# A change to a kernel

A Trainium2 kernel in Tile. Each change is traced through the code before it is run; then its result is given, and at the end why.

## The inputs

From the reference program:

~~~python
D_MODEL = 1024
BATCH = 1
SEQ = 1024
DEPTH = 1
GRID_W = 64
CTX_LEN = 256
N_MIXERS = 2
CONV_WIDTH = 3
GLA_HEADS = 4
GLA_DK_TOT = D_MODEL // 2
GLA_DV_TOT = D_MODEL
GLA_DK = GLA_DK_TOT // GLA_HEADS
GLA_DV = GLA_DV_TOT // GLA_HEADS
GLA_GATE_RANK = 16
GLA_TAU = 16.0
GLA_CHUNK = 64
D_FF = -(-8 * D_MODEL // (3 * 256)) * 256
N_ADA = 6
EPS = 1e-6
kernel_name = "hybrid_conv_gla_diffusion_trunk"
_drawn_inputs = setup_inputs
def setup_inputs(seed: int = 0) -> dict:
    key = jax.random.key(seed)
    ks = jax.random.split(key, 24)
    n_conv = (DEPTH + N_MIXERS - 1) // N_MIXERS
    n_gla = DEPTH // N_MIXERS
    nrm = lambda k, shape, s: jax.random.normal(k, shape, jnp.float32) * s
    d = D_MODEL
    return {
        "x": nrm(ks[0], (BATCH, SEQ, d), 1.0),
        "c": nrm(ks[1], (BATCH, d), 1.0),
        "ctx": nrm(ks[2], (BATCH, CTX_LEN, d), 1.0),
        "c_ctx": nrm(ks[3], (d,), 1.0),
        "ada_w": nrm(ks[4], (DEPTH, d, N_ADA * d), 0.5 * d ** -0.5),
        "ada_b": nrm(ks[5], (DEPTH, N_ADA * d), 0.01),
        "norm1_g": 1.0 + nrm(ks[6], (DEPTH, d), 0.02),
        "norm2_g": 1.0 + nrm(ks[7], (DEPTH, d), 0.02),
        "conv_w_in": nrm(ks[8], (n_conv, d, 3 * d), d ** -0.5),
        "conv_w": nrm(ks[9], (n_conv, CONV_WIDTH, d), CONV_WIDTH ** -0.5),
        "conv_w_out": nrm(ks[10], (n_conv, d, d), d ** -0.5),
        "gla_w_in": nrm(ks[11], (n_gla, d, 2 * GLA_DK_TOT + 2 * GLA_DV_TOT), d ** -0.5),
        "gla_b_r": nrm(ks[12], (n_gla, GLA_DV_TOT), 0.01),
        "gla_w_a1": nrm(ks[13], (n_gla, 2, d, GLA_GATE_RANK), d ** -0.5),
        "gla_w_a2": nrm(ks[14], (n_gla, 2, GLA_GATE_RANK, GLA_DK_TOT), GLA_GATE_RANK ** -0.5),
        "gla_b_a": nrm(ks[15], (n_gla, 2, GLA_DK_TOT), 0.01),
        "gla_norm_g": 1.0 + nrm(ks[16], (n_gla, GLA_DV), 0.02),
        "gla_w_out": nrm(ks[17], (n_gla, GLA_DV_TOT, d), GLA_DV_TOT ** -0.5),
        "ffn_w_in": nrm(ks[18], (DEPTH, d, 2 * D_FF), d ** -0.5),
        "ffn_w_out": nrm(ks[19], (DEPTH, D_FF, d), D_FF ** -0.5),
        "final_g": 1.0 + nrm(ks[20], (d,), 0.02),
    }
def setup_inputs(seed=0):
    import zlib
    import numpy as np
    out = dict(_drawn_inputs(seed))
    spreads = {}
    factors = {'ada_b': 3.418, 'norm1_g': 4.455, 'norm2_g': 34.029, 'final_g': 8.688}
    for name, (base, spread) in spreads.items():
        noise = np.random.default_rng([zlib.crc32(name.encode()), seed]).standard_normal(out[name].shape)
        drawn = base * np.exp(spread * noise) if base else spread * noise
        out[name] = __import__('jax').numpy.asarray(drawn.astype(out[name].dtype))
    for name, factor in factors.items():
        out[name] = (out[name] * factor).astype(out[name].dtype)
    return out
~~~

## The kernel

This version passes the check below.

~~~python
import itertools
from contextlib import ExitStack, nullcontext
import concourse.bass as bass
import concourse.tile as tile
from concourse import mybir
from concourse.masks import make_identity
from concourse._compat import with_exitstack
F32 = mybir.dt.float32
F32R = mybir.dt.float32r
AF = mybir.ActivationFunctionType
ALU = mybir.AluOpType
ENG = mybir.EngineType
P = 128
H = 512
GRID_W = 64
EPS = 1e-6
TERMS = ((0, 0), (0, 1), (1, 0))
@with_exitstack
def trunk_kernel(ctx: ExitStack, tc: tile.TileContext, x, c, ada_w, ada_b, norm1_g, norm2_g,
                 conv_w_in, conv_w, conv_w_out, ffn_w_in, ffn_w_out, final_g, out):
    nc = tc.nc
    x, out = x[0], out[0]
    T, D = x.shape
    KD = D // P
    KH = KD // 2
    NT = T // P
    TH = H // P
    FF = ffn_w_out.shape[1]
    NF = FF // P
    FH = NF // 2
    ada_w = ada_w[0]
    conv_w_in, conv_w_out, conv_w = conv_w_in[0], conv_w_out[0], conv_w[0]
    ffn_w_in, ffn_w_out = ffn_w_in[0], ffn_w_out[0]
    cst = ctx.enter_context(tc.tile_pool(name="cst", bufs=1))
    sb = ctx.enter_context(tc.tile_pool(name="sb", bufs=1))
    dram = ctx.enter_context(tc.tile_pool(name="dram", bufs=1, space=bass.MemoryType.DRAM))
    psp = ctx.enter_context(tc.tile_pool(name="psp", bufs=8, space=bass.MemoryType.PSUM))
    def f(ap):
        return ap.bitcast(F32)
    def t_s(name, shape, dt=F32):
        return sb.tile(shape, dt, name=name, tag="s", bufs=32)
    def t_sr(name, shape):
        return t_s(name, shape, F32R)
    def t_wop(name, shape):
        return sb.tile(shape, F32R, name=name, tag="wop", bufs=8)
    def t_wraw(name, shape):
        return sb.tile(shape, F32, name=name, tag="wraw", bufs=5)
    def t4(name, shape=None):
        return sb.tile(shape or [P, D], F32, name=name, tag="t4", bufs=3)
    def t2(name, shape=None):
        return sb.tile(shape or [P, H], F32, name=name, tag="t2", bufs=6)
    def tiny(name):
        return sb.tile([P, 1], F32, name=name, tag="tiny", bufs=8)
    def bank(name):
        return psp.tile([P, H], F32, name=name, tag="ps")
    def sub(o, a, b):
        return nc.vector.tensor_tensor(o, a, b, op=ALU.subtract)
    def add(o, a, b):
        return nc.vector.tensor_tensor(o, a, b, op=ALU.add)
    def mul(o, a, b):
        return nc.vector.tensor_tensor(o, a, b, op=ALU.mult)
    def split(hi, lo, raw):
        nc.scalar.copy(hi, raw)
        sub(lo, raw, f(hi))
    def in_order(*engines):
        return tc.manual_schedule(engines=set(engines))
    ident = cst.tile([P, P], F32, name="ident")
    ones = cst.tile([P, 1], F32, name="ones")
    mhalf = cst.tile([P, 1], F32, name="mhalf")
    def rows_of(name, vectors):
        rows = t2(name)[:, :P]
        nc.vector.memset(rows, 0.0)
        for r, queue, v in vectors:
            v = v.rearrange("o (k p) -> (o k) p", p=P)
            queue.dma_start(rows[r:r + v.shape[0], :], v)
        return rows
    def columns_of(name, n, rows):
        ps = bank(f"{name}_ps")
        nc.tensor.transpose(ps[:, :P], rows, ident)
        cols = cst.tile([P, n], F32, name=name)
        nc.vector.tensor_copy(cols, ps[:, :n])
        return cols
    R_C, R_G1, R_AB, R_G2, R_CW = 0, KD, 2 * KD, 0, KD
    rows1 = rows_of("rows1", ((R_C, nc.scalar, c), (R_AB, nc.scalar, ada_b), (R_G1, nc.gpsimd, norm1_g)))
    make_identity(nc, ident)
    nc.gpsimd.memset(ones, 1.0)
    nc.gpsimd.memset(mhalf, -0.5)
    rows2 = rows_of("rows2", ((R_G2, nc.gpsimd, norm2_g), (R_CW, nc.gpsimd, conv_w)))
    nc.scalar.activation(rows1[:KD, :], rows1[:KD, :], AF.Silu)
    cols = columns_of("cols", 8 * KD, rows1)
    cs, g1c, ab = cols[:, R_C:R_C + KD], cols[:, R_G1:R_G1 + KD], cols[:, R_AB:]
    ab1 = cst.tile([P, 6 * KD], F32, name="ab1")
    nc.vector.tensor_scalar(ab1, ab, 1.0, None, op0=ALU.add)
    aw = ada_w.rearrange("(k p) (j d) -> p k j d", p=P, j=6)
    class Ada:
        def __init__(self, j0, nj, d0, w, tiles, direct=0, accs=1):
            self.j0, self.d0, self.w = j0, d0, w
            self.name = f"ada{j0}_{d0}"
            self.acc = [t2(f"{self.name}_acc{i}", [P, nj, w]) for i in range(accs)]
            kk = D // (nj * w)
            self.rows = []
            for k0 in range(0, KD, kk):
                raw = next(tiles)(f"{self.name}_w{k0}", [P, kk, nj, w])
                for j in range(nj):
                    self.last_load = nc.sync.dma_start(raw[:, :, j, :], aw[:, k0:k0 + kk, j0 + j, d0:d0 + w]).ins
                self.rows += [raw[:, i] for i in range(kk)]
            self.done, self.upto = 0, KD - direct
        def sums(self, n=KD):
            for k in range(self.done, min(self.done + n, self.upto)):
                acc, by = self.acc[k % len(self.acc)], cs[:, k:k + 1]
                if k < len(self.acc):
                    nc.vector.tensor_scalar(acc, self.rows[k], by, None, op0=ALU.mult)
                else:
                    nc.vector.scalar_tensor_tensor(acc, self.rows[k], by, acc, op0=ALU.mult, op1=ALU.add)
                self.done = k + 1
        def total(self):
            self.ps = []
            for i in range(self.w // P):
                ps = bank(f"{self.name}_ps{i}")
                for j in range(2):
                    parts = [(self.rows[k], cs[:, k:k + 1]) for k in range(self.upto, KD)] + [(acc, ones) for acc in self.acc]
                    for n, (rows, by) in enumerate(parts):
                        nc.tensor.matmul(ps[:, j:j + 1], lhsT=rows[:, j, i * P:(i + 1) * P], rhs=by,
                                         start=n == 0, stop=n == len(parts) - 1)
                self.ps.append(ps)
        def columns(self, g, scale, shift):
            for i, ps in enumerate(self.ps):
                k, j0 = self.d0 // P + i, self.j0
                nc.vector.tensor_scalar(scale[:, k:k + 1], ps[:, 1:2], ab1[:, (j0 + 1) * KD + k:(j0 + 1) * KD + k + 1],
                                        g[:, k:k + 1], op0=ALU.add, op1=ALU.mult)
                nc.vector.tensor_scalar(shift[:, k:k + 1], ps[:, 0:1], ab[:, j0 * KD + k:j0 * KD + k + 1], None, op0=ALU.add)
        def row(self, to):
            ps = bank(f"{self.name}_ps")
            nc.tensor.matmul(ps[0:1, :], lhsT=ones, rhs=self.acc[0][:, 0, :], start=True, stop=True)
            b = t2(f"{self.name}_b")
            nc.gpsimd.dma_start(b[0:1, :], ada_b[0:1, self.j0 * D + self.d0:self.j0 * D + self.d0 + self.w])
            add(b[0:1, :], ps[0:1, :], b[0:1, :])
            nc.gpsimd.dma_start(to[:, self.d0:self.d0 + self.w], b[0:1, :])
    scale1, shift1, scale2, shift2 = [cst.tile([P, KD], F32, name=n) for n in ("scale1", "shift1", "scale2", "shift2")]
    def rstd_of(sums, name):
        ms = tiny(f"{name}_ms")
        nc.gpsimd.tensor_scalar(ms, sums, 1.0 / D, EPS, op0=ALU.mult, op1=ALU.add)
        r = tiny(f"{name}_r")
        nc.gpsimd.tensor_tensor(r, ms, mhalf, op=ALU.pow)
        return r
    QUARTER = {(0, 0): "11", (0, 1): "12", (1, 0): "21", (1, 1): "22"}
    A = {}
    def a_tiles(name, kp):
        A[name, kp] = [t_sr(f"A{name}{s}{kp}", [P, 2, H]) for s in "hl"]
        return A[name, kp]
    def operand(name, kp, raw):
        split(*a_tiles(name, kp), raw)
    xT = [[t_s(f"xT{h}_{kp}", [P, 2, H]) for kp in range(KH)] for h in range(2)]
    class Tokens:
        def __init__(self, t):
            self.t, self.h, self.i, self.ps = t, t // TH, t % TH, {}
            self.x = t_s(f"x{t}", [P, D])
            nc.sync.dma_start(self.x, x[t * P:(t + 1) * P, :])
        def squares(self):
            self.ss = tiny(f"x{self.t}_ss")
            nc.scalar.activation(xT[1][self.i].rearrange("p k t -> p (k t)"), self.x, AF.Square, accum_out=self.ss)
        def rstd(self):
            self.r = rstd_of(self.ss, f"x{self.t}")
        def scale(self):
            if self.h == 0:
                nc.vector.tensor_scalar(self.x, self.x, self.r, None, op0=ALU.mult)
            else:
                nc.scalar.mul(self.x, self.x, self.r)
        def transposes(self, g):
            self.ps[g] = bank(f"xT{self.t}_{g}")
            for i in range(4):
                k = 4 * g + i
                nc.tensor.transpose(self.ps[g][:, i * P:(i + 1) * P], self.x[:, k * P:(k + 1) * P], ident)
        def copies(self, g, vector=(False, False)):
            for kp, vector in zip((2 * g, 2 * g + 1), vector):
                o = xT[self.h][kp][:, :, self.i * P:(self.i + 1) * P]
                src = self.ps[g][:, (kp % 2) * 2 * P:(kp % 2 + 1) * 2 * P].rearrange("p (k t) -> p k t", k=2)
                if vector:
                    nc.vector.tensor_copy(o, src)
                else:
                    nc.scalar.copy(o, src)
    def h_of(k, h):
        hi, lo = A[QUARTER[h, k // KH], k % KH // 2]
        return hi[:, k % 2, :], lo[:, k % 2, :]
    def modulate1(k, h):
        o = xT[h][k // 2][:, k % 2, :]
        nc.scalar.activation(o, o, AF.Identity, scale=scale1[:, k:k + 1], bias=shift1[:, k:k + 1])
        nc.scalar.copy(h_of(k, h)[0], o)
    def low1(k, h):
        hi, lo = h_of(k, h)
        sub(lo, xT[h][k // 2][:, k % 2, :], f(hi))
    C0 = 2
    JS = (2, 1, 0)
    for h in range(1):
        for kp in range(2):
            a_tiles("11", kp), a_tiles("12", kp)
    w0, w0raw, ps0 = [None] * KD, [None] * KD, {}
    def load0(k):
        w0raw[k] = t_wraw(f"w0r_{k}", [P, 3, C0 * P])
        nc.sync.dma_start(w0raw[k], conv_w_in[k * P:(k + 1) * P, :].rearrange("p (j n) -> p j n", j=3)[:, :, :C0 * P])
    def high0(k):
        w0[k] = [(t_sr if k % 2 else t_wop)(f"w0{s}_{k}", [P, 3, C0 * P]) for s in "hl"]
        nc.scalar.copy(w0[k][0], w0raw[k])
    def low0(k):
        sub(w0[k][1], w0raw[k], f(w0[k][0]))
    def term0(k, h, cts=range(C0)):
        for ct in cts:
            for j in JS:
                if k == 0:
                    ps0[ct, j, h] = bank(f"u{ct}_{j}_{h}")
                for i, (wi, hi) in enumerate(TERMS):
                    mm = nc.tensor.matmul(ps0[ct, j, h], lhsT=w0[k][wi][:, j, ct * P:(ct + 1) * P], rhs=h_of(k, h)[hi],
                                          start=(k == 0 and i == 0), stop=(k == KD - 1 and i == 2))
        return mm.ins
    vd = dram.tile([KD, P, T], F32, name="vd")
    def convolve(ct, u, cv):
        cw = [cwc[:, t * KD + ct:t * KD + ct + 1] for t in range(3)]
        nc.scalar.mul(cv, u, cw[1])
        u3 = u.rearrange("p (r w) -> p r w", w=GRID_W)
        cv3 = cv.rearrange("p (r w) -> p r w", w=GRID_W)
        nc.vector.scalar_tensor_tensor(cv3[:, :, 1:], u3[:, :, :-1], cw[0], cv3[:, :, 1:], op0=ALU.mult, op1=ALU.add)
        nc.vector.scalar_tensor_tensor(cv3[:, :, :-1], u3[:, :, 1:], cw[2], cv3[:, :, :-1], op0=ALU.mult, op1=ALU.add)
    def mixed0(ct, h):
        u, cv = [t2(f"{n}{ct}_{h}") for n in ("u", "cv")]
        nc.scalar.copy(u, ps0[ct, 2, h])
        mul(u, ps0[ct, 1, h], u)
        convolve(ct, u, cv)
        mul(cv, ps0[ct, 0, h], cv)
        nc.gpsimd.dma_start(vd[ct, :, h * H:(h + 1) * H], cv)
    class Pair:
        PLAN = {"P1": ("X", "11"), "P6": ("X", "S2"), "P7": ("X", "S3"), "P4": ("X", "22"), "P2": ("Y", "12"),
                "P5": ("Z", "S1"), "P3": ("Z", "S4")}
        def __init__(self, name, columns, tile=t_wop):
            self.name, self.w, self.banks, self.raw = name, {}, {}, []
            for j, src in enumerate(columns):
                raw = t_wraw(f"wr_{name}_{j}", [P, KD, P])
                self.last_load = nc.sync.dma_start(raw, src.rearrange("(k p) n -> p k n", p=P)).ins
                self.raw.append(raw)
            self.weight("P1", self.raw[0][:, :KH, :], tile)
            self.weight("P2", self.raw[0][:, KH:, :], tile)
        def weight(self, pname, raw, tile=t_wop):
            w = self.w[pname] = tile(f"B{pname}_{self.name}", [P, 2, KH, P])
            split(w[:, 0], w[:, 1], raw)
        def weights(self, tile=t_wop):
            (b11, b21), (b12, b22) = [(raw[:, :KH, :], raw[:, KH:, :]) for raw in self.raw]
            sub(b11, b12, b11)
            self.weight("P5", b11, tile)
            self.weight("P3", b22)
            sub(b12, b22, b12)
            sub(b22, b22, b11)
            self.weight("P6", b22, tile)
            self.weight("P7", b12, tile)
            sub(b21, b21, b22)
            self.weight("P4", b21, tile)
        def products(self, *names):
            for name in names:
                into, aname = self.PLAN[name]
                first = into not in self.banks
                if first:
                    self.banks[into] = bank(f"{into}_{self.name}")
                ps, w = self.banks[into], self.w[name]
                for kp in range(2):
                    for kk in range(2):
                        for i, (wi, hi) in enumerate(TERMS):
                            mm = nc.tensor.matmul(ps, lhsT=w[:, wi, 2 * kp + kk, :], rhs=A[aname, kp][hi][:, kk, :],
                                                  start=(first and kp == 0 and kk == 0 and i == 0),
                                                  stop=(kp == 1 and kk == 1 and i == 2),
                                                  skip_group_check=not first)
                self.last_mm = mm.ins
                self.after(name, ps)
        def after(self, name, ps):
            if name == "P1":
                self.e = t4(f"e_{self.name}")
                self.p1, self.u2 = self.e[:, :H], self.e[:, H:]
                nc.scalar.copy(self.p1, ps)
            elif name == "P6":
                nc.scalar.copy(self.u2, ps)
            elif name == "P7":
                self.u3 = t2(f"u3_{self.name}")
                nc.scalar.copy(self.u3, ps)
                self.c22(self.banks["Z"], self.u3)
            elif name == "P2":
                self.c11(ps, self.p1)
            elif name == "P4":
                self.c21(ps)
            elif name == "P3":
                self.c12(ps, self.u2)
                self.finish()
        def finish(self):
            pass
    def in_turn(pairs, between=None):
        prev = None
        for p in itertools.chain(pairs, [None]):
            started = p is not None and "X" in p.banks
            if p is not None:
                if started and "P6" not in p.w:
                    p.weights()
                p.products("P6" if started else "P1")
            if prev is not None:
                prev.products("P4", "P3")
                if between:
                    between(prev)
            if p is not None:
                if "P6" not in p.w:
                    p.weights()
                if "Y" not in p.banks:
                    p.products("P2")
                if not started:
                    p.products("P6")
                p.products("P5", "P7")
            prev = p
    class Mix(Pair):
        def __init__(self, ct, j, prev):
            self.ct, self.j, self.prev = ct, j, prev
            self.o = prev.o if prev else {}
            super().__init__(f"m{ct}_{j}", [conv_w_in[:, j * D + (ct + i) * P:j * D + (ct + i + 1) * P] for i in range(2)],
                             t_sr if ct == C0 and j > 0 else t_wop)
        def to(self, i, h):
            if self.j == 2 and i not in self.o:
                self.o[i] = t_s(f"u{self.ct + i}", [P, 2, H])
            return self.o[i][:, h, :]
        def c11(self, ps, p1):
            if self.j == 2:
                add(self.to(0, 0), ps, p1)
            else:
                add(p1, ps, p1)
                mul(self.to(0, 0), self.to(0, 0), p1)
        def c21(self, ps):
            if self.j == 2:
                nc.scalar.copy(self.to(0, 1), ps)
            else:
                mul(self.to(0, 1), ps, self.to(0, 1))
        def c22(self, ps, u3):
            if self.j == 2:
                add(self.to(1, 1), ps, u3)
            else:
                add(u3, ps, u3)
                mul(self.to(1, 1), self.to(1, 1), u3)
        def c12(self, ps, u2):
            if self.j == 2:
                add(self.to(1, 0), ps, u2)
            else:
                add(u2, ps, u2)
                mul(self.to(1, 0), self.to(1, 0), u2)
        def finish(self):
            if self.j == 1:
                for i in range(2):
                    cv = t_s(f"cv{self.ct + i}", [P, 2, H])
                    convolve(self.ct + i, self.o[i].rearrange("p h t -> p (h t)"), cv.rearrange("p h t -> p (h t)"))
                    self.o[i] = cv
            elif self.j == 0:
                for i in range(2):
                    nc.gpsimd.dma_start(vd[self.ct + i].rearrange("p (h t) -> p h t", h=2), self.o[i])
    def operands(raw):
        s1 = [t_wraw(f"S1_{kp}", [P, 2, H]) for kp in range(2)]
        for kp in range(2):
            add(s1[kp], raw[1][kp], raw[1][kp + 2])
            operand("S1", kp, s1[kp])
        yield
        for kp in range(2):
            sub(raw[1][kp], raw[0][kp], raw[1][kp])
            sub(raw[0][kp], s1[kp], raw[0][kp])
            operand("S2", kp, raw[0][kp])
        yield
        for kp in range(2):
            operand("S3", kp, raw[1][kp])
        yield
        for kp in range(2):
            sub(raw[0][kp + 2], raw[0][kp + 2], raw[0][kp])
            operand("S4", kp, raw[0][kp + 2])
        yield
    def mixes():
        for ct in range(C0, KD, 2):
            p = None
            for j in JS:
                p = Mix(ct, j, p)
                yield p
    with in_order(ENG.SP, ENG.DVE, ENG.Activation, ENG.PE):
        xs = [Tokens(t) for t in range(TH)]
        pieces = []
        for k, n, direct, tiles in ((0, 1, 2, (t_s, t_s)), (1, 1, 0, (t_s, t_s)), (2, 1, 1, (t4, t4)), (3, 1, 1, (t4, t_wraw)),
                                    (4, 2, 1, (t_s,) * 4), (6, 2, 1, (t4, t4, t4, t_wraw))):
            pieces.append((k, n, direct, iter(tiles)))
        started = {}
        def start(i):
            k, n, direct, tiles = pieces[i]
            p = Ada(0, 2, k * P, n * P, tiles, direct, 2)
            p.ks = range(k, k + n)
            for kk in p.ks:
                load0(kk)
                started[kk] = p
        def columns(k):
            started[k].total()
            started[k].columns(g1c, scale1, shift1)
        start(0), start(1)
        p = started[0]
        for i in range(TH):
            xs[i].squares()
            xs[i].rstd()
        for i in range(TH):
            if i == TH - 1:
                p.sums(3)
            xs[i].scale()
            for g in range(2):
                xs[i].transposes(g)
                if i < TH - 1:
                    xs[i].copies(g)
        p.sums()
        high0(0)
        for g in range(2):
            xs[-1].copies(g, (g == 1, True))
        columns(0)
        modulate1(0, 0)
        high0(1)
        low0(0)
        started[1].sums(2)
        low1(0, 0)
        started[1].sums()
        nxt = 2
        mix = mixes()
        for k in range(KD):
            if nxt < len(pieces):
                start(nxt)
                nxt += 1
            if k == 1:
                cols2 = columns_of("cols2", 4 * KD, rows2)
                g2c, cwc = cols2[:, R_G2:R_G2 + KD], cols2[:, R_CW:]
            if k + 1 == KD:
                term0(k, 0)
                break
            q = started[k + 1]
            r = started.get(q.ks[-1] + 1)
            n = KD // len(q.ks)
            term0(k, 0, (0,))
            if r:
                r.sums(n // 2)
            if k + 1 == q.ks[0]:
                columns(k + 1)
            term0(k, 0, (1,))
            modulate1(k + 1, 0)
            if k + 2 < KD:
                high0(k + 2)
            low0(k + 1)
            if r:
                r.sums(n // 4)
            low1(k + 1, 0)
            if r:
                r.sums(n // 4)
            if k == 5:
                xs = [Tokens(TH + i) for i in range(TH)]
                for i in range(TH):
                    xs[i].squares()
                    xs[i].rstd()
            if k == 6:
                for i in range(TH):
                    xs[i].scale()
                two = [next(mix) for _ in range(2)]
        mixed0(0, 0)
        for m in two:
            m.products("P1")
        mixed0(1, 0)
        for i in range(TH):
            for g in range(2):
                xs[i].transposes(g)
                xs[i].copies(g, (False, g == 1))
        for m in two:
            m.products("P2")
    for kp in range(2):
        a_tiles("21", kp), a_tiles("22", kp)
    for k in range(KD):
        modulate1(k, 1)
        low1(k, 1)
        term0(k, 1)
    ops = operands(xT)
    next(ops)
    for ct in range(C0):
        mixed0(ct, 1)
    for _ in ops:
        pass
    g_rows = [dram.tile([1, D], F32, name=f"g{n}_row") for n in (1, 2)]
    pieces = [(2, 1, 0, H), (2, 1, H, H)] + [(3, 2, d0, 2 * P) for d0 in range(0, D, 2 * P)]
    pending = []
    small = itertools.cycle([t_wraw])
    def finish_piece(p=None):
        a = pending.pop(0)
        with tc.issue_after(p.last_mm) if p else nullcontext():
            if a.j0 == 3:
                a.total()
                a.columns(g2c, scale2, shift2)
            else:
                a.row(g_rows[a.j0 == 5])
    def start_piece(p):
        with tc.issue_after(p.last_load):
            a = Ada(*pieces.pop(0), small)
        a.sums()
        pending.append(a)
    def between_mixes(p):
        if pending and p.j == 2:
            finish_piece(p)
        if pending and p.j == 0:
            finish_piece(p)
        if pieces and p.j != 1:
            start_piece(p)
    in_turn(itertools.chain(two, mix), between_mixes)
    wo = []
    for k in range(KD):
        raw = t_wraw(f"wor_{k}", [P, D])
        nc.sync.dma_start(raw, conv_w_out[k * P:(k + 1) * P, :])
        wo.append([t_sr(f"wo{s}_{k}", [P, D]) for s in "hl"])
        split(*wo[k], raw)
    g1 = t_wraw("g1", [P, D])
    nc.gpsimd.dma_start(g1, g_rows[0].broadcast_to([P, D]))
    x1d = dram.tile([T, D], F32, name="x1d")
    h2 = [[None] * KH, [None] * KH]
    def h2_of(t, xn):
        h, ts = t // TH, slice((t % TH) * P, (t % TH + 1) * P)
        for g in range(2):
            ps2 = bank(f"x1T{t}_{g}")
            for i in range(4):
                k = 4 * g + i
                nc.tensor.transpose(ps2[:, i * P:(i + 1) * P], xn[:, k * P:(k + 1) * P], ident)
            for i in range(4):
                k = 4 * g + i
                if t % TH == 0 and k % 2 == 0:
                    h2[h][k // 2] = t_s(f"h2_{k}_{h}", [P, 2, H])
                o, src = h2[h][k // 2][:, k % 2, ts], ps2[:, i * P:(i + 1) * P]
                if i % 2:
                    nc.scalar.activation(o, src, AF.Identity, scale=scale2[:, k:k + 1], bias=shift2[:, k:k + 1])
                else:
                    nc.vector.tensor_scalar(o, src, scale2[:, k:k + 1], shift2[:, k:k + 1], op0=ALU.mult, op1=ALU.add)
    def v_tile(t, parts):
        hi, lo = [t_wop(f"v{s}_t{t}", [P, KD, P]) for s in "hl"]
        for a, b in parts:
            nc.sync.dma_start(f(lo[:, a:b, :]), vd[a:b, :, t * P:(t + 1) * P].rearrange("k p t -> p k t"))
            split(hi[:, a:b, :], lo[:, a:b, :], f(lo[:, a:b, :]))
        return hi, lo
    ys, vt, xr = {}, {}, {}
    def y_steps(t, ks, at=None, then=None):
        if t not in ys:
            ys[t] = [bank(f"y{t}_{n}") for n in range(2)]
        for k in ks:
            for n in range(2):
                for i, (vi, wi) in enumerate(TERMS):
                    mm = nc.tensor.matmul(ys[t][n], lhsT=vt[t][vi][:, k, :], rhs=wo[k][wi][:, n * H:(n + 1) * H],
                                          start=(k == 0 and i == 0), stop=(k == KD - 1 and i == 2))
            if k == at:
                with tc.issue_after(mm.ins):
                    then()
    def residual(t):
        xt = t4(f"xr{t}")
        nc.sync.dma_start(xt, x[t * P:(t + 1) * P, :])
        x1 = t4(f"x1_{t}")
        last = t == NT - 1
        ss = [tiny(f"x1_{t}_ss{n}") for n in range(1 + last)]
        for n in range(2):
            ns = slice(n * H, (n + 1) * H)
            mul(x1[:, ns], ys[t][n], g1[:, ns])
            add(x1[:, ns], x1[:, ns], xt[:, ns])
            if last:
                nc.scalar.activation(xt[:, ns], x1[:, ns], AF.Square, accum_out=ss[n])
        if last:
            add(ss[0], ss[0], ss[1])
        else:
            nc.scalar.activation(xt, x1, AF.Square, accum_out=ss[0])
        nc.gpsimd.dma_start(x1d[t * P:(t + 1) * P, :], x1)
        r = rstd_of(ss[0], f"x1_{t}")
        nc.scalar.mul(xt, x1, r)
        xr[t] = xt
    K0 = KD - 2
    for t in range(2):
        vt[t] = v_tile(t, ((0, K0), (K0, KD)))
        y_steps(t, range(K0))
    while pending:
        finish_piece()
    for t in range(2):
        vt[t + 2] = v_tile(t + 2, ((0, KD),))
        y_steps(t, range(K0, KD))
        residual(t)
    for t in range(2, NT):
        if t + 2 < NT:
            vt[t + 2] = v_tile(t + 2, ((0, KD),))
        def then():
            for i in range(t - 1 if t > 2 else 0, t):
                h2_of(i, xr[i])
        y_steps(t, range(KD), 4, then)
        residual(t)
        if t == TH + 1:
            for kp in range(2):
                operand("11", kp, h2[0][kp])
    for kp in range(2):
        operand("12", kp, h2[0][kp + 2])
    class Gate(Pair):
        def __init__(self, ft):
            self.ft = ft
            super().__init__(f"f{ft}", [ffn_w_in[:, j * FF + ft * P:j * FF + (ft + 1) * P] for j in range(2)])
        def c11(self, ps, p1):
            self.sa = t2(f"sa_{self.ft}")
            add(self.sa, ps, p1)
            nc.scalar.activation(self.sa, self.sa, AF.Silu)
        def c21(self, ps):
            self.sc = t2(f"sc_{self.ft}")
            nc.scalar.activation(self.sc, ps, AF.Silu)
        def c22(self, ps, u3):
            add(u3, ps, u3)
        def c12(self, ps, u2):
            add(u2, ps, u2)
        def finish(self):
            at = self.at = t_s(f"a_{self.ft}", [P, 2, H])
            mul(at[:, 1, :], self.u3, self.sc)
            mul(at[:, 0, :], self.u2, self.sa)
    ad = {n: dram.tile([FH, P, H], F32, name=f"ad_{n}") for n in ("11", "12", "22", "S1", "S2", "S3", "S4")}
    acts = {}
    sums_left = []
    def spill(p):
        i = p.ft % FH
        acts[p.ft] = p.at
        if p.ft < FH:
            nc.gpsimd.dma_start(ad["11"][i], p.at[:, 0, :])
            return
        nc.gpsimd.dma_start(ad["12"][i], p.at[:, 0, :])
        nc.gpsimd.dma_start(ad["22"][i], p.at[:, 1, :])
        if i == FH - 1:
            sums_left.append(i)
        else:
            spill_sums(i)
    def spill_sums(i):
        a, at = acts.pop(i), acts.pop(i + FH)
        sx, sy = t_s(f"asx_{i}", [P, 2, H]), t_s(f"asy_{i}", [P, 2, H])
        add(sx[:, 0, :], a[:, 1, :], at[:, 1, :])
        sub(sx[:, 1, :], sx[:, 0, :], a[:, 0, :])
        sub(sy[:, 0, :], a[:, 0, :], a[:, 1, :])
        sub(sy[:, 1, :], at[:, 0, :], sx[:, 1, :])
        nc.gpsimd.dma_start(ad["S1"][i], sx[:, 0, :])
        nc.gpsimd.dma_start(ad["S2"][i], sx[:, 1, :])
        nc.gpsimd.dma_start(ad["S3"][i], sy[:, 0, :])
        nc.gpsimd.dma_start(ad["S4"][i], sy[:, 1, :])
    order = [ft for i in range(FH) for ft in (i, i + FH)]
    two = [Gate(ft) for ft in order[:2]]
    for p in two:
        p.weights(t_sr)
    three = two + [Gate(order[2])]
    for p in two:
        p.products("P1")
    h2_of(NT - 1, xr[NT - 1])
    three[2].products("P1")
    for p in three:
        p.products("P2")
    ops = operands(h2)
    next(ops)
    for p in two:
        p.products("P5")
    next(ops)
    for p in two:
        p.products("P6")
    next(ops)
    for p in two:
        p.products("P7")
    for kp in range(2):
        operand("22", kp, h2[1][kp + 2])
    for p in two:
        p.products("P4")
    next(ops)
    for p in two:
        p.products("P3")
        spill(p)
    pieces += [(5, 1, 0, H), (5, 1, H, H)]
    def between_gates(p):
        spill(p)
        if pending:
            finish_piece(p)
        elif pieces:
            start_piece(p)
    in_turn(itertools.chain(three[2:], map(Gate, order[3:])), between_gates)
    queued = []
    def load(o, src):
        with tc.issue_after(queued[-1]) if queued else nullcontext():
            queued.append(nc.sync.dma_start(o, src).ins)
    ksteps = [(k, min(2, FH - k)) for k in range(0, FH, 2)]
    wq = {"11": (0, 0), "12": (0, 1), "21": (1, 0), "22": (1, 1)}
    tchain = {}
    def wsource(pname, k, n):
        def part(name, where=t_wraw):
            o = where(f"w3_{pname}_{name}_{k}", [P, 2, H])
            kh, nh = wq[name]
            r0 = (kh * FH + k) * P
            load(o[:, :n], ffn_w_out[r0:r0 + n * P, nh * H:(nh + 1) * H].rearrange("(k p) n -> p k n", p=P))
            return o[:, :n]
        if pname == "P1":
            return part("11")
        if pname == "P2":
            o = part("21")
            sub(tchain[k], o, tchain[k])
            return o
        if pname == "P3":
            return part("22")
        if pname == "P5":
            tchain[k] = part("12", t_s)
            sub(tchain[k], tchain[k], part("11"))
        elif pname == "P6":
            sub(tchain[k], part("22"), tchain[k])
        elif pname == "P7":
            o = part("22")
            sub(o, o, part("12"))
            return o
        return tchain[k]
    top, bot = [None] * TH, [None] * TH
    L, R = slice(0, H), slice(H, D)
    def x1_part(t, name, cols, tile):
        x1 = tile(f"{name}{t}", [P, cols.stop - cols.start])
        load(x1, x1d[t * P:(t + 1) * P, cols])
        return x1
    def residual_part(t, z, to, x1, cols):
        mul(to, z, g2[:, cols])
        add(to, to, x1)
        i = 2 * t + (cols is R)
        nc.scalar.activation(x1, to, AF.Square, accum_out=parts[:, i:i + 1])
    parts = cst.tile([P, 2 * NT], F32, name="parts")
    x1b = [None] * TH
    def top_left(t):
        zl = top[t][:, L]
        residual_part(t, zl, zl, x1_part(t, "x1l", L, t2), L)
        mul(zl, zl, fg[:, L])
    def rstd_sum(t):
        s = tiny(f"z{t}_ss")
        add(s, parts[:, 2 * t:2 * t + 1], parts[:, 2 * t + 1:2 * t + 2])
        return rstd_of(s, f"z{t}")
    def epilogue(pname, t, z):
        if pname == "P1":
            top[t] = t_s(f"top{t}", [P, D])
            nc.scalar.copy(top[t][:, L], z)
        elif pname == "P5":
            bot[t] = t_s(f"bot{t}", [P, D])
            nc.scalar.copy(bot[t][:, R], z)
        elif pname == "P6":
            nc.scalar.copy(top[t][:, R], z)
        elif pname == "P2":
            add(top[t][:, L], z, top[t][:, L])
            add(top[t][:, R], top[t][:, R], bot[t][:, R])
            if t < 2:
                top_left(t)
        elif pname == "P7":
            nc.scalar.copy(bot[t][:, L], z)
            x1 = x1b[t] = x1_part(t + TH, "x1", slice(0, D), t_s)
            zr = bot[t][:, R]
            add(zr, bot[t][:, L], zr)
            residual_part(t + TH, zr, zr, x1[:, R], R)
            mul(zr, zr, fg[:, R])
            if t >= 2:
                top_left(t)
        elif pname == "P3":
            zr = top[t][:, R]
            add(zr, z, zr)
            residual_part(t, zr, zr, x1_part(t, "x1r", R, t2), R)
            r = rstd_sum(t)
            nc.vector.scalar_tensor_tensor(zr, zr, r, fg[:, R], op0=ALU.mult, op1=ALU.mult)
            nc.scalar.mul(top[t][:, L], top[t][:, L], r)
            nc.gpsimd.dma_start(out[t * P:(t + 1) * P, :], top[t])
        else:
            zl, rows = bot[t][:, L], out[(t + TH) * P:(t + TH + 1) * P]
            residual_part(t + TH, z, zl, x1b[t][:, L], L)
            r = rstd_sum(t + TH)
            nc.vector.scalar_tensor_tensor(zl, zl, r, fg[:, L], op0=ALU.mult, op1=ALU.mult)
            nc.scalar.mul(bot[t][:, R], bot[t][:, R], r)
            nc.sync.dma_start(rows[:, L], zl)
            nc.scalar.dma_start(rows[:, R], bot[t][:, R])
    zx = [None] * TH
    done = None
    for pname, aname in (("P1", "11"), ("P5", "S1"), ("P6", "S2"), ("P2", "12"), ("P7", "S3"), ("P3", "S4"), ("P4", "22")):
        into_x = pname in ("P1", "P6", "P7", "P4")
        fresh = pname == "P1" or not into_x
        zs = zx if into_x else [None] * TH
        if fresh:
            zs[:] = [bank(f"z{pname}_{t}") for t in range(TH)]
        ops = []
        final = pname == "P4"
        def weights3(k, n):
            wr = wsource(pname, k, n)
            wt = t_sr if final and k >= 8 else t_wop
            w = [wt(f"w3{s}_{pname}_{k}", [P, 2, H])[:, :n] for s in "hl"]
            nc.scalar.copy(w[0], wr)
            return w, wr
        def tokens3(k, n):
            hi, lo = [t_sr(f"a3{s}_{pname}_{k}", [P, 2, H])[:, :n] for s in "hl"]
            load(f(lo), ad[aname][k:k + n].rearrange("k p t -> p k t"))
            nc.scalar.copy(hi, f(lo))
            return (hi, lo), f(lo)
        def low3(k):
            for (hi, lo), raw in ops[k // 2]:
                sub(lo, raw, f(hi))
        def steps(t, k):
            (a, _), (w, _) = ops[k // 2]
            for i, (ai, wi) in enumerate(TERMS):
                mm = nc.tensor.matmul(zs[t], lhsT=a[ai][:, k % 2, t * P:(t + 1) * P], rhs=w[wi][:, k % 2, :],
                                      start=(fresh and k == 0 and i == 0), stop=(k == FH - 1 and i == 2),
                                      skip_group_check=not fresh)
            return mm.ins
        early = {k: weights3(k, n) for k, n in ksteps[:2]} if pname == "P1" else {}
        group = TH - 1 if final else TH
        for k, n in ksteps:
            ops.append((tokens3(k, n), early.get(k) or weights3(k, n)))
            if k >= 2:
                low3(k - 2)
                while sums_left:
                    spill_sums(sums_left.pop())
                for kk in range(k - 2, k):
                    for t in range(group):
                        steps(t, kk)
                if done and k // 2 - 1 < TH:
                    epilogue(done[0], k // 2 - 1, done[1][k // 2 - 1])
            if pname == "P6" and k == 4:
                g2, fg = t_s("g2", [P, D]), t_s("fg", [P, D])
                load(g2, g_rows[1].broadcast_to([P, D]))
                load(fg, final_g.rearrange("(o d) -> o d", o=1).broadcast_to([P, D]))
        low3(FH - 1)
        for t in range(group):
            mm = steps(t, FH - 1)
        if final:
            for t in range(group):
                epilogue(pname, t, zs[t])
            with tc.issue_after(mm):
                for k in range(FH):
                    steps(TH - 1, k)
            epilogue(pname, TH - 1, zs[TH - 1])
        done = (pname, zs)
_INS = ["x", "c", "ada_w", "ada_b", "norm1_g", "norm2_g", "conv_w_in", "conv_w", "conv_w_out",
        "ffn_w_in", "ffn_w_out", "final_g"]
_OUTS = [((1, 1024, 1024), "float32")]
def kernel(**inputs):
    import numpy as _np
    import concourse.bacc as _bacc
    import concourse.tile as _tile
    from concourse import mybir as _mybir
    from concourse.bass_utils import run_bass_kernel_spmd as _run
    nc = _bacc.Bacc("TRN2", target_bir_lowering=False, num_devices=1)
    arrays, args = {}, []
    for name in _INS:
        a = _np.ascontiguousarray(inputs[name])
        arrays[f"in_{name}_dram"] = a
        args.append(nc.dram_tensor(f"in_{name}_dram", a.shape, _mybir.dt.from_np(a.dtype), kind="ExternalInput").ap())
    for i, (shape, dtype) in enumerate(_OUTS):
        dt = _mybir.dt.from_np(_np.dtype(dtype))
        args.append(nc.dram_tensor(f"out_{i}_dram", shape, dt, kind="ExternalOutput").ap())
    with _tile.TileContext(nc) as tc:
        trunk_kernel(tc, *args)
    r = _run(nc, [arrays], core_ids=[0])
    got = tuple(r.results[0][f"out_{i}_dram"] for i in range(len(_OUTS)))
    return got[0]
~~~

## The check

Each version is built for the chip and then run in the instruction-level simulator with its race detector on. The run must end, and the outputs must be finite and agree with the reference within bounds. A version can fail by a data race, a semaphore race, a deadlock, NaN or inf, wrong values, a read of memory that it has not written, or a refusal by the build. The simulator fills memory that was never written with NaN and refuses most reads of bytes that still belong to an earlier tile. Tile gives a tile its slot at its first write; tiles of one tag take their slots in the order in which the code first writes them, while other ready work may be reordered; a deadlock over slots is found when the kernel is built.

## Change 1, to the kernel above

~~~diff
--- before.py
+++ after.py
@@ -93,7 +93,7 @@
     nc.vector.tensor_scalar(ab1, ab, 1.0, None, op0=ALU.add)
     aw = ada_w.rearrange("(k p) (j d) -> p k j d", p=P, j=6)
     class Ada:
-        def __init__(self, j0, nj, d0, w, tiles, direct=0, accs=1):
+        def __init__(self, j0, nj, d0, w, tiles, accs=1):
             self.j0, self.d0, self.w = j0, d0, w
             self.name = f"ada{j0}_{d0}"
             self.acc = [t2(f"{self.name}_acc{i}", [P, nj, w]) for i in range(accs)]
@@ -104,9 +104,9 @@
                 for j in range(nj):
                     self.last_load = nc.sync.dma_start(raw[:, :, j, :], aw[:, k0:k0 + kk, j0 + j, d0:d0 + w]).ins
                 self.rows += [raw[:, i] for i in range(kk)]
-            self.done, self.upto = 0, KD - direct
+            self.done = 0
         def sums(self, n=KD):
-            for k in range(self.done, min(self.done + n, self.upto)):
+            for k in range(self.done, min(self.done + n, KD)):
                 acc, by = self.acc[k % len(self.acc)], cs[:, k:k + 1]
                 if k < len(self.acc):
                     nc.vector.tensor_scalar(acc, self.rows[k], by, None, op0=ALU.mult)
@@ -118,10 +118,9 @@
             for i in range(self.w // P):
                 ps = bank(f"{self.name}_ps{i}")
                 for j in range(2):
-                    parts = [(self.rows[k], cs[:, k:k + 1]) for k in range(self.upto, KD)] + [(acc, ones) for acc in self.acc]
-                    for n, (rows, by) in enumerate(parts):
-                        nc.tensor.matmul(ps[:, j:j + 1], lhsT=rows[:, j, i * P:(i + 1) * P], rhs=by,
-                                         start=n == 0, stop=n == len(parts) - 1)
+                    for n, acc in enumerate(self.acc):
+                        nc.tensor.matmul(ps[:, j:j + 1], lhsT=acc[:, j, i * P:(i + 1) * P], rhs=ones,
+                                         start=n == 0, stop=n == len(self.acc) - 1)
                 self.ps.append(ps)
         def columns(self, g, scale, shift):
             for i, ps in enumerate(self.ps):
@@ -377,23 +376,22 @@
                 yield p
     with in_order(ENG.SP, ENG.DVE, ENG.Activation, ENG.PE):
         xs = [Tokens(t) for t in range(TH)]
-        pieces = []
-        for k, n, direct, tiles in ((0, 1, 2, (t_s, t_s)), (1, 1, 0, (t_s, t_s)), (2, 1, 1, (t4, t4)), (3, 1, 1, (t4, t_wraw)),
-                                    (4, 2, 1, (t_s,) * 4), (6, 2, 1, (t4, t4, t4, t_wraw))):
-            pieces.append((k, n, direct, iter(tiles)))
-        started = {}
-        def start(i):
-            k, n, direct, tiles = pieces[i]
-            p = Ada(0, 2, k * P, n * P, tiles, direct, 2)
+        spans = [(0, 1, (t_s, t_s)), (1, 1, (t_s, t_s)), (2, 2, (t4, t4, t4, t_wraw)), (4, 2, (t_s,) * 4),
+                 (6, 2, (t4, t4, t4, t_wraw))]
+        def piece():
+            k, n, tiles = spans.pop(0)
+            p = Ada(0, 2, k * P, n * P, iter(tiles), 2)
             p.ks = range(k, k + n)
             for kk in p.ks:
                 load0(kk)
-                started[kk] = p
-        def columns(k):
-            started[k].total()
-            started[k].columns(g1c, scale1, shift1)
-        start(0), start(1)
-        p = started[0]
+            return p
+        def columns(p):
+            p.columns(g1c, scale1, shift1)
+            for k in p.ks:
+                modulate1(k, 0)
+                if k + 1 < KD:
+                    high0(k + 1)
+        p, r = piece(), piece()
         for i in range(TH):
             xs[i].squares()
             xs[i].rstd()
@@ -409,52 +407,35 @@
         high0(0)
         for g in range(2):
             xs[-1].copies(g, (g == 1, True))
-        columns(0)
-        modulate1(0, 0)
-        high0(1)
         low0(0)
-        started[1].sums(2)
-        low1(0, 0)
-        started[1].sums()
-        nxt = 2
+        p.total()
+        columns(p)
         mix = mixes()
-        for k in range(KD):
-            if nxt < len(pieces):
-                start(nxt)
-                nxt += 1
-            if k == 1:
-                cols2 = columns_of("cols2", 4 * KD, rows2)
-                g2c, cwc = cols2[:, R_G2:R_G2 + KD], cols2[:, R_CW:]
-            if k + 1 == KD:
+        while p:
+            then = piece() if spans else None
+            for k in p.ks:
+                if r:
+                    r.sums(KD // len(p.ks))
+                low1(k, 0)
+                if k + 1 < KD:
+                    low0(k + 1)
+                if k == p.ks[-1] and r:
+                    r.total()
                 term0(k, 0)
-                break
-            q = started[k + 1]
-            r = started.get(q.ks[-1] + 1)
-            n = KD // len(q.ks)
-            term0(k, 0, (0,))
+                if k == 1:
+                    cols2 = columns_of("cols2", 4 * KD, rows2)
+                    g2c, cwc = cols2[:, R_G2:R_G2 + KD], cols2[:, R_CW:]
             if r:
-                r.sums(n // 2)
-            if k + 1 == q.ks[0]:
-                columns(k + 1)
-            term0(k, 0, (1,))
-            modulate1(k + 1, 0)
-            if k + 2 < KD:
-                high0(k + 2)
-            low0(k + 1)
-            if r:
-                r.sums(n // 4)
-            low1(k + 1, 0)
-            if r:
-                r.sums(n // 4)
-            if k == 5:
+                columns(r)
+            if not then and r:
                 xs = [Tokens(TH + i) for i in range(TH)]
                 for i in range(TH):
                     xs[i].squares()
                     xs[i].rstd()
-            if k == 6:
                 for i in range(TH):
                     xs[i].scale()
                 two = [next(mix) for _ in range(2)]
+            p, r = r, then
         mixed0(0, 0)
         for m in two:
             m.products("P1")
~~~

### Trace

1. The diff, in order.
 - `Ada.__init__` loses `direct`; positional arguments are now `(j0, nj, d0, w, tiles, accs)`. `upto` is gone.
 - `sums` runs up to `KD`. `total` multiplies only the accumulators by `ones` (tag `ps`, one bank per 128 columns of `w`).
 - The spans become 1, 1, 2, 2, 2 columns wide; `(2,1)` and `(3,1)` merge into `(2, 2, (t4, t4, t4, t_wraw))`. Tags touched: `t2`, `t4`, `s`, `wraw`.
 - `columns(p)` now also issues `modulate1` and `high0` for every k of the piece.
 - The loop walks pieces: `r.sums`, `low1`, `low0`, `r.total()`, `term0`, `cols2` at k=1, then `columns(r)`. Tokens of the second half move to the end of the iteration for piece (4,5).

2. Arguments. `Ada(0, 2, k * P, n * P, iter(tiles), 2)` binds accs=2. Later calls `Ada(*pieces.pop(0), small)` bind four values and the tiles, accs=1. `pieces` is assigned afresh before its later use, and `started` has no remaining reader. All binds are sound.

3. Sum values. With accs=2, k=0 and 1 start the accumulators by `tensor_scalar`, and 2..7 accumulate. Span 0 gets `p.sums(3)` and then `p.sums()`, reaching 8. While p has one k, r gets `sums(8)`; with two k's it gets 4 + 4. Every piece has all eight rows before `total()`: for (2,2) at k=1, for (4,2) at k=3, for (6,2) at k=5. The matmuls of one column run start on acc 0 and stop on acc 1. The j=1 group's start clears bits of the bank, but the j=0 group has finished and its data stay; the values hold.

4. Loop order of the operands. Before the loop: `high0(0)`, `low0(0)`, `total`, then `columns(p)` gives `modulate1(0)` and `high0(1)`.
 - k=0: `low1(0)`, `low0(1)` after `high0(1)`, `r.total()`, `term0(0)`; then `columns(span 1)` gives `modulate1(1)`, `high0(2)`.
 - k=1: `low1(1)`, `low0(2)`, `total` of span (2,2), `term0(1)`, `cols2`; then `columns` gives `modulate1(2)`, `high0(3)`, `modulate1(3)`, `high0(4)`.
 - k=2 does `low0(3)` and k=3 does `low0(4)`. `w0raw[4]` is loaded by the `piece()` at the head of the k=1 iteration, so it exists before `high0(4)`.
 - k=7: `k + 1 < KD` is false and r is None.
 No operand is read before its write.

5. SBUF slots. Could the merged piece starve `t4` (3) or `wraw` (5)? Piece (2,2) takes three `t4` and one `wraw`, joined in `wraw` by w0r_0..3, for 5 in total. Piece (4,2) wants w0r_4 and w0r_5; w0r_0 and w0r_1 are released by `low0(0)` and `low0(1)`, both earlier on DVE. Piece (6,2) needs three `t4`, released by the sums at k=1 because nothing is direct any more. `t2`: rows1, rows2 and four accumulators fill 6; rows1 and span 0's pair are released before (2,2)'s pair is written. `wop`: even k use 4 x 2 = 8. These counts fit.

6. PSUM slots: `psp` has `bufs=8` and one tag, `ps`.
 - k=0: `r.total()` for span 1 (w=128) takes 1 bank; `term0(0,0)` first writes `ps0[ct, j, 0]` for ct in 0..1 and j in 2,1,0, which is 6 banks. Live: 7. The `columns(r)` of span 1 releases its bank, leaving 6.
 - The six `ps0` banks accumulate through k=7 (`stop=(k == KD - 1 ...)`) and are read only in `mixed0`, after the loop.
 - k=1: r is the (2,2) piece with w=256. `range(self.w // P)` runs twice and takes 2 banks. Live: 8.
 - Then, still at k=1, `cols2 = columns_of("cols2", ...)` calls `bank("cols2_ps")` and writes it with `nc.tensor.transpose`. That is a ninth bank.

7. Question: can one of the eight be released before that transpose? Older banks (token transposes, span 0's total) are already gone from the count and cannot help. The two total banks are read only by `p.columns(g1c, scale1, shift1)`, whose `nc.vector.tensor_scalar(... ps[:, 1:2] ...)` and `ps[:, 0:1]` are issued by `columns(r)` after the inner for loop, so after `cols2`.
 Could those reads overtake on DVE? The block runs under `in_order(ENG.SP, ENG.DVE, ENG.Activation, ENG.PE)`, a manual schedule of DVE and PE in code order. `columns_of` ends with `nc.vector.tensor_copy(cols, ps[:, :n])`, a DVE instruction placed before the `tensor_scalar` reads. The cycle is:
 - the transpose of rows2 (PE) waits for a bank;
 - the bank is released by `columns(r)` (DVE);
 - `columns(r)` stands behind `tensor_copy(cols, ...)` on DVE;
 - `tensor_copy` waits for the transpose.
 The `ps0` banks offer no other way out: their readers in `mixed0` also follow `term0(7)` on PE, behind the stuck transpose. The cycle is closed.

8. Contrast with the version before: at k=1, `cols2` came when only `ps0` (6) was live, since span 1's bank had been read during k=0 and span 2's `columns(2)` came after `cols2`. That gave 7 banks. For (4,2) and (6,2) the total took 6 + 2 = 8 with no `cols2` beside it. In the new order (4,2) and (6,2) also reach exactly 8, and `columns(r)` follows without another `bank`; only the merged (2,2) piece at k=1 meets the extra bank.

9. Remaining places. The second-half tokens are built when `then` is None and r is (6,7): `squares` writes `xT[1]`, and its transposes come after the loop, after `mixed0(0, 0)`. Their banks need `ps0` releases from `mixed0`, as issued. `two` takes its mixes once. No separate fault shows.

10. Weighing: values and SBUF slots hold. The nine-bank demand at k=1 does not depend on timing, since both engines follow code order there, and it precedes anything the simulator could compare. The forecast is a deadlock over PSUM slots, found while the kernel is built. The remaining doubt is whether the manual schedule binds DVE as strictly as its use suggests.

Verdict before the run: it deadlocks (chance of passing: 4 in 100).

### Result

The version deadlocked.

~~~text
DeadlockException: Deadlock detected!
Tile cols2_ps_370 (needed by I-371, InstMatmult from kernel.py::79) is waiting for a slot of tag 'ps' of pool 'psp' (bufs=8); all of that tag's slots are held by ada0_256_ps0_342, ada0_256_ps1_347, u0_0_0_291, u0_1_0_287, u0_2_0_283, u1_0_0_303, u1_1_0_299, u1_2_0_295.
Tile w0r_7_404 (needed by I-405, InstDMACopy from kernel.py::199) is waiting for a slot of tag 'wraw' of pool 'sb' (bufs=5); all of that tag's slots are held by ada0_768_w6_399, w0r_3_266, w0r_4_328, w0r_5_330, w0r_6_402.
If the tiles on a line above must be live at the same time, raise bufs= for their tag or give some of them another tag.
  line 824, in kernel: with _tile.TileContext(nc) as tc:
~~~

## Trying a fix

Steps 6 and 7 found it: `cols2_ps_370` is the ninth `ps` bank beside six `u…` banks and `ada0_256_ps0_342`/`ps1_347`. The message's `w0r_7_404` line follows: `w0r_3_266` awaits `low0(3)` beyond the block. The repair puts `cols2` behind `columns(r)`, keeping the merged piece.

~~~diff
--- before.py
+++ after.py
@@ -423,9 +423,9 @@
                     r.total()
                 term0(k, 0)
-                if k == 1:
-                    cols2 = columns_of("cols2", 4 * KD, rows2)
-                    g2c, cwc = cols2[:, R_G2:R_G2 + KD], cols2[:, R_CW:]
             if r:
                 columns(r)
+            if p.ks[-1] == 1:
+                cols2 = columns_of("cols2", 4 * KD, rows2)
+                g2c, cwc = cols2[:, R_G2:R_G2 + KD], cols2[:, R_CW:]
             if not then and r:
                 xs = [Tokens(TH + i) for i in range(TH)]
~~~

The reads in `columns(r)` now precede the `cols2` copy on DVE, so both total banks can be freed; six `ps0` banks and `cols2_ps` make seven. `w0r_7` gets its slot from `low0(3)` at k=2. The risk is tight counts later: tag `s` reaches 32 with the second-half tokens and four `two` weights, and `wraw` reaches 5 with `w0r_7`. Both fit, so a pass is likely. Chance of passing: 86 in 100.

The patched version passed the check.

The run confirms that `cols2` fits behind `columns(r)` and that no second fault shows in the check; the patched version was not run on a chip. The patch cures the fault and keeps the merged piece. It gives up the earlier place of `cols2`: its transpose can no longer go ahead of the reads in `columns(r)`, since it needs a bank that they free. The code shows no other place to mend.

## Why change 1 failed

The rule that decides the case, that a tile needs a free slot of its tag at its first write, is stated with the check and confirmed by the message. An engine held to code order cannot bring forward the read that would free the slot.

Before the change each total was followed at once by its `columns`, and `columns(2)` came after `cols2`, so no total bank was live beside it.

On a chip. The build stops while the instructions are being ordered, so no program exists and nothing reaches a chip.

The trace in hindsight. The forecast of a deadlock was right, and steps 6 and 7 decided it; both hold. The result settles the doubt of step 10, whether the manual schedule binds DVE strictly enough: the total banks were not released ahead of the `cols2` copy. Step 5 counts `wraw` only up to piece (4,2); `w0r_7` of piece (6,2) gets its slot once DVE reaches `low0(3)`, and the patched version bears this out: with only `cols2` moved, that wait no longer stops the build. No step rested on left-out lines.

To carry over. When a change widens a piece or delays the reader of a tile, in PSUM or SBUF, count the live tiles of its tag at every first write of another tile of that tag between producer and reader. Then check whether the reader that frees a slot stands, by its data or by a schedule that fixes engine order, behind the instruction that waits for one.
